# A change to a kernel

A Trainium2 kernel in Tile. Each change is traced through the code before it is run; then its result is given, and at the end why.

## The inputs

From the reference program:

~~~python
D_MODEL = 1024
BATCH = 1
SEQ = 2048
DEPTH = 2
DEC_BATCH = 1
DEC_SEQ = 32
PAST_LEN = 1024
CHUNK = 64
HEAD_DIM = 64
H_A = 8
KV_A = 2
WINDOW_A = 128
N_PREV_A = WINDOW_A // CHUNK
H_B = 8
N_PREV_B = 8
BAND_B = N_PREV_B * CHUNK
MAX_REL = 128
ROPE_THETA = 10000.0
D_LRU = D_MODEL
N_BLOCKS = 16
BLOCK = D_LRU // N_BLOCKS
CONV_W = 4
C_GATE = 8.0
N_AB = (DEPTH + 1) // 2
N_LRU = DEPTH // 2
EPS = 1e-6
PROJ_SIZES = (H_A * HEAD_DIM, KV_A * HEAD_DIM, KV_A * HEAD_DIM, H_A * HEAD_DIM,
              H_B * HEAD_DIM, H_B * HEAD_DIM, H_B * HEAD_DIM, H_B * HEAD_DIM)
IN_AB = sum(PROJ_SIZES)
MIX_AB = (H_A + H_B) * HEAD_DIM
kernel_name = 'hybrid_stream_swa_band_rglru_step'
_drawn_inputs = setup_inputs
def setup_inputs(seed: int = 0) -> dict:
    key = jax.random.key(seed)
    ks = jax.random.split(key, 24)
    wa_rows = min(WINDOW_A, PAST_LEN)
    wb_rows = min(BAND_B, PAST_LEN)
    f32 = jnp.float32
    nrm = lambda k, shape, sc: jax.random.normal(k, shape, f32) * sc
    ac = jax.random.uniform(ks[22], (N_LRU, D_LRU), f32, minval=0.9, maxval=0.999)
    a_base = ac ** (1.0 / C_GATE)
    return {
        'x_prompt': nrm(ks[0], (BATCH, SEQ, D_MODEL), 1.0),
        'x_sample': nrm(ks[1], (DEC_BATCH, DEC_SEQ, D_MODEL), 1.0),
        'cache_a_k': nrm(ks[2], (N_AB, DEC_BATCH, wa_rows, KV_A, HEAD_DIM), 1.0),
        'cache_a_v': nrm(ks[3], (N_AB, DEC_BATCH, wa_rows, KV_A, HEAD_DIM), 1.0),
        'cache_b_k': nrm(ks[4], (N_AB, DEC_BATCH, wb_rows, H_B, HEAD_DIM), 1.0),
        'cache_b_v': nrm(ks[5], (N_AB, DEC_BATCH, wb_rows, H_B, HEAD_DIM), 1.0),
        'state_c_h': nrm(ks[6], (N_LRU, DEC_BATCH, D_LRU), 0.5),
        'state_c_conv': nrm(ks[7], (N_LRU, DEC_BATCH, CONV_W - 1, D_LRU), 1.0),
        'ln_pre': 1.0 + nrm(ks[8], (DEPTH, D_MODEL), 0.05),
        'ln_post': 1.0 + nrm(ks[9], (DEPTH, D_MODEL), 0.05),
        'w_in_ab': nrm(ks[10], (N_AB, D_MODEL, IN_AB), D_MODEL ** -0.5),
        'sinks_a': nrm(ks[11], (N_AB, H_A), 0.5),
        'relpos_b': nrm(ks[12], (N_AB, H_B, 2 * MAX_REL + 1), 0.1),
        'w_out_ab': nrm(ks[13], (N_AB, MIX_AB, D_MODEL), MIX_AB ** -0.5),
        'w_in_c': nrm(ks[14], (N_LRU, D_MODEL, 2 * D_LRU), D_MODEL ** -0.5),
        'conv_c_w': nrm(ks[15], (N_LRU, CONV_W, D_LRU), CONV_W ** -0.5),
        'conv_c_b': nrm(ks[16], (N_LRU, D_LRU), 0.01),
        'gate_c_wa': nrm(ks[17], (N_LRU, N_BLOCKS, BLOCK, BLOCK), BLOCK ** -0.5),
        'gate_c_ba': nrm(ks[18], (N_LRU, D_LRU), 0.01),
        'gate_c_wx': nrm(ks[19], (N_LRU, N_BLOCKS, BLOCK, BLOCK), BLOCK ** -0.5),
        'gate_c_bx': nrm(ks[20], (N_LRU, D_LRU), 0.01),
        'lambda_c': jnp.log(a_base) - jnp.log1p(-a_base),
        'w_out_c': nrm(ks[21], (N_LRU, D_LRU, D_MODEL), D_LRU ** -0.5),
    }
def setup_inputs(seed=0):
    import zlib
    import numpy as np
    out = dict(_drawn_inputs(seed))
    spreads = {}
    factors = {'sinks_a': 8.0, 'gate_c_ba': 23.096, 'gate_c_bx': 8.0}
    for name, (base, spread) in spreads.items():
        noise = np.random.default_rng([zlib.crc32(name.encode()), seed]).standard_normal(out[name].shape)
        drawn = base * np.exp(spread * noise) if base else spread * noise
        out[name] = __import__('jax').numpy.asarray(drawn.astype(out[name].dtype))
    for name, factor in factors.items():
        out[name] = (out[name] * factor).astype(out[name].dtype)
    return out
~~~

## The kernel

This version passes the check below. Parts that the changes do not touch are left out, as marked.

~~~python
from contextlib import ExitStack
import numpy as np
import concourse.bass as bass
import concourse.tile as tile
from concourse import mybir
from concourse._compat import with_exitstack
F32 = mybir.dt.float32
F32R = mybir.dt.float32r
AF = mybir.ActivationFunctionType
OP = mybir.AluOpType
AX = mybir.AxisListType
D = 1024
KT = 8
SEQ = 2048
PAD = 4
DEC = 32
S0 = SEQ + PAD
TOK = S0 + DEC
BLK = 352
T0 = [0, 352, 704, 1056, 1408, 1760]
BW = [352, 352, 352, 352, 352, 324]
NEG = -1.0e30
EPS = 1e-6
BIG = 3.0e38
N0 = 26
NVEC = 14
NWT = 3
CHK = 4
LOOK = {"A": 0.6, "V": 0.6, "G": 0.6, "SP": 1.5, "PE": 0.0}
EPSR = 0.1
PRE = 110.0
PF, PW, PA, PAS, PT = 0, 3, 2, 1, 1.5
VPEN, SPM = 0.0, 0.0
PK, PV = 2, 2
def f32(ap):
    return ap.bitcast(F32)
def _cols(ap):
    n = 1
    for x in ap.shape[1:]:
        n *= x
    return n
class Eng:
    def __init__(self, sch, name, eng):
        self.sch, self.name, self.eng = sch, name, eng
    def __getattr__(self, op):
        fn = getattr(self.eng, op)
        def call(*a, **k):
            k2 = dict(k)
            outs = [k2[x] for x in ("out", "accum_out") if hasattr(k2.get(x), "tensor")]
            aps = [x for x in a if hasattr(x, "tensor")]
            if "out" not in k2:
                outs.append(aps[0])
                aps = aps[1:]
            ins = aps + [v for x, v in k2.items() if x not in ("out", "accum_out") and hasattr(v, "tensor")]
            r = fn(*a, **k)
            self.sch.book(self.name, op, outs, ins, a, k)
            return r
# ... lines 58 to 60 left out
    def __init__(self, eng, ins=(), rings=(), cost=None, func=None):
        self.eng = eng if isinstance(eng, tuple) else (eng,)
        self.ins, self.rings, self.cost, self.func = ins, rings, cost, func
        self.since = None
class Ring:
    def __init__(self, sch, pool, shape, dtype, tag, bufs, halves=False):
        self.sch, self.tag = sch, tag
        ts = [pool.tile(shape, dtype, tag=f"{tag}_{i}", name=f"{tag}_{i}", bufs=1) for i in range(bufs)]
        if halves:
            sch.halves.update(t.tensor.name for t in ts)
            ts = [t[x:x + 64] for t in ts for x in (0, 64)]
        self.idle = [(0.0, i, t) for i, t in enumerate(ts)]
    def when(self, k=0):
        return sorted(x[0] for x in self.idle)[k] if k < len(self.idle) else None
    def get(self):
        x = min(self.idle, key=lambda z: z[:2])
        self.idle.remove(x)
        return x[2]
    def release(self, t):
        n = self.sch.kid(t)
        assert all(self.sch.kid(x[2]) != n for x in self.idle)
        self.idle.append((max(self.sch.w.get(n, 0.0), self.sch.r.get(n, 0.0)), self.sch.n, t))
class Sched:
    def __init__(self):
        self.t = {"PE": 0.0, "A": 0.0, "V": 0.0, "G": 0.0, "SP": 0.0, "DMA": 0.0}
        self.w, self.r, self.key = {}, {}, {}
        self.procs = []
        self.now = 0.0
        self.n = 0
        self.tab = None
        self.halves = set()
    def kid(self, ap):
        n = ap.tensor.name
        return (n, ap.start_partition()) if n in self.halves else n
# ... lines 95 to 147 left out
    def set(self, key, t=None):
        self.key[key] = self.now if t is None else t
    def spawn(self, gen, prio):
        self.n += 1
        p = [prio, self.n, gen, None]
        p[3] = next(gen, None)
        if p[3] is not None:
            self.procs.append(p)
            self.procs.sort(key=lambda q: (q[0], q[1]))
# ... lines 157 to 176 left out
    def pick(self, req):
# ... lines 178 to 182 left out
        best = None
        for i, e in enumerate(req.eng):
            if e == "PE":
                if t <= self.now + EPSR / 2:
# ... lines 187 to 199 left out
    def resume(self, p, e):
        req = p[3]
        tiles = [g.get() for g in req.rings]
        try:
            p[3] = p[2].send((e, tiles) if len(req.eng) > 1 else tiles)
        except StopIteration:
            self.procs.remove(p)
# ... lines 207 to 231 left out
                    if p[3].since is not None:
                        t = max(t, p[3].since + 1.0)
                    nxt = t if nxt is None else min(nxt, t)
                if nxt is None:
                    if until():
                        return
                    raise RuntimeError("stuck: " + "; ".join(
                        f"{p[0]} {p[2].__name__} {p[3].eng} {[x if isinstance(x, tuple) else '' for x in p[3].ins]} "
                        f"{[g.tag for g in p[3].rings if g.when() is None]} line {p[2].gi_frame.f_lineno}" for p in self.procs))
                self.now = max(self.now + 0.01, nxt)
@with_exitstack
def hybrid_kernel(ctx, tc, I, O):
    nc = tc.nc
    sch = Sched()
    V, A, G, PE, SP = [Eng(sch, n, e) for n, e in (("V", nc.vector), ("A", nc.scalar), ("G", nc.gpsimd),
                                                  ("PE", nc.tensor), ("SP", nc.sync))]
    ENG = {"V": V, "A": A, "G": G}
    R, spawn = Req, sch.spawn
    ctx.enter_context(tc.manual_schedule())
    const = ctx.enter_context(tc.tile_pool(name="const", bufs=1))
    dram = ctx.enter_context(tc.tile_pool(name="dram", bufs=1, space=bass.MemoryType.DRAM))
    wp = ctx.enter_context(tc.tile_pool(name="wp", bufs=1))
    hp = ctx.enter_context(tc.tile_pool(name="hp", bufs=1))
    xp = ctx.enter_context(tc.tile_pool(name="xp", bufs=1))
    pacc = ctx.enter_context(tc.tile_pool(name="pacc", bufs=1, space=bass.MemoryType.PSUM))
    pmisc = ctx.enter_context(tc.tile_pool(name="pmisc", bufs=1, space=bass.MemoryType.PSUM))
    def ring(pool, shape, tag, bufs, dtype=F32):
        return Ring(sch, pool, shape, dtype, tag, bufs)
    def dt(name, shape):
        return dram.tile(shape, F32, name=name, tag=name)
    kA, qA = dt("kA", [2, 128, TOK]), dt("qA", [2, 512, TOK])
    kB, qB = dt("kB", [2, 512, TOK]), dt("qB", [2, 512, TOK])
    kAs, kBs = dt("kAs", [2, 128, 160]), dt("kBs", [2, 512, 544])
    vA = dt("vA", [TOK, 2, 128])
    vB = [dt(f"vB{p}", [TOK, 2, 128]) for p in range(4)]
    vAs, vBs = dt("vAs", [160, 2, 128]), dt("vBs", [544, 8, 128])
    oT, zT, x2T = dt("oT", [D, TOK]), dt("zT", [D, TOK]), dt("x2T", [D, TOK])
    WSEQ = []
    for b in range(3):
        WSEQ += [I["w0"][i] for i in range(N0)]
    for b in range(3):
        WSEQ += [I["wo0"][i] for i in range(8)]
    for b in range(3):
        WSEQ += [I["w1"][i] for i in range(16)]
        WSEQ += [I["wo1"][i] for i in range(8)]
    WSEQ += [I["wo1"][i] for i in range(8)]
    wstr = ring(wp, [128, KT, 128], "wst", 2)
    whr, wlr = ring(wp, [128, KT, 128], "wh", NWT, F32R), ring(wp, [128, KT, 128], "wl", NWT, F32R)
    wst, wt = {}, {}
    def w_load():
        for i, src in list(enumerate(WSEQ))[2:]:
            t, = yield R("SP", rings=[wstr])
            SP.dma_start(out=t.rearrange("p k c -> p (k c)"), in_=src)
            wst[i] = t
            sch.set(("wst", i))
    def w_split():
        for i in range(2, len(WSEQ)):
            e, (h, l) = yield R(("A", "V"), [("wst", i), lambda: sch.w.get(wst[i].tensor.name)], [whr, wlr], cost=(0.95, 0.6))
            s = wst.pop(i)
            if e == "A":
                A.copy(h, s)
            else:
                V.tensor_copy(h, s)
            e, _ = yield R(("V", "G"), [h], cost=(1.14, 2.3))
            ENG[e].tensor_tensor(l, s, f32(h), OP.subtract)
            wstr.release(s)
            wt[i] = (h, l)
            sch.set(("W", i), sch.w[l.tensor.name])
    def w_done(i):
        h, l = wt.pop(i)
        whr.release(h)
        wlr.release(l)
    def ct(name, shape, d=F32):
        return const.tile(shape, d, name=name, tag=name)
    vec = ct("vec", [128, NVEC, 8])
    ident = ct("ident", [128, 128])
    ones = ct("ones", [128, 128])
    V.memset(ones, 1.0)
    epsT = ct("epsT", [128, 1])
    V.memset(epsT, EPS)
    warm = ct("warm", [128, 1])
    A.activation(warm, epsT, AF.Sqrt)
    sk = ct("sk", [128, 8])
    nsk = ct("nsk", [128, 8])
    stc = ct("stc", [128, 8, 3])
    amask = ct("amask", [128, 256])
    V.memset(amask, 0.0)
    V.memset(amask[0:64, 192:256], NEG)
    V.memset(amask[64:128, 0:64], NEG)
    hist = ct("hist", [128, 8, 3])
    V.memset(hist, 0.0)
    hcar = ct("hcar", [128, 8])
    V.memset(hcar, 0.0)
    zpad = ct("zpad", [128, 8, PAD])
    V.memset(zpad, 0.0)
    hsmp = ct("hsmp", [128, 8])
    csmp = ct("csmp", [128, 8, 3])
    c4 = ct("c4", [128, 8])
    cm2 = ct("cm2", [128, 8])
    hba = ct("hba", [128, 8])
    hbx = ct("hbx", [128, 8])
    LN_PRE, LN_POST, CW, CB, BA, BX, LAM, H0 = 0, 2, 4, 8, 9, 10, 11, 12
    def late_consts():
        yield R("SP")
        SP.dma_start(out=stc, in_=I["stc"])
        SP.dma_start(out=oT[:, SEQ:S0].rearrange("(k p) t -> p k t", p=128), in_=zpad)
        V.tensor_scalar(hba, vec[:, BA], 0.5, None, OP.mult)
        V.tensor_scalar(hbx, vec[:, BX], 0.5, None, OP.mult)
        lam = vec[:, LAM]
        e, z, z2, q, m = [ct(f"lg{i}", [128, 8]) for i in range(5)]
        yield R("V")
        V.tensor_scalar(e, lam, -1.0, None, OP.mult)
        V.tensor_tensor(e, lam, e, OP.max)
        yield R("A", [e], func="exp")
        A.activation(e, e, AF.Exp, scale=-1.0)
        yield R("V", [e])
        V.tensor_scalar(z, e, 2.0, None, OP.add)
        V.reciprocal(z, z)
        V.tensor_tensor(z, z, e, OP.mult)
        V.tensor_tensor(z2, z, z, OP.mult)
        V.tensor_scalar(q, z2, 1.0 / 19.0, None, OP.mult)
        for n in (17, 15, 13, 11, 9, 7, 5, 3):
            yield R("V", [q])
            V.scalar_tensor_tensor(q, q, 1.0 / n, z2, OP.add, OP.mult)
        yield R("V", [q])
        V.scalar_tensor_tensor(q, q, 1.0, z, OP.add, OP.mult)
        V.tensor_scalar(m, lam, 0.0, None, OP.min)
        V.scalar_tensor_tensor(m, q, -2.0, m, OP.mult, OP.add)
        V.tensor_scalar(c4, m, 4.0, None, OP.mult)
        V.tensor_scalar(cm2, m, -2.0, None, OP.mult)
    RT = [(hp.tile([128, KT, 704], F32R, name="r0h", tag="r0h"), hp.tile([128, KT, 704], F32R, name="r0l", tag="r0l")), None]
    xtr = ring(xp, [128, KT, 176], "xt", 2)
    xrr = ring(xp, [128, KT, 176], "xr", 1)
    sqr = ring(xp, [128, KT // 2, 176], "sq", 1)
    ssr = ring(xp, [128, BLK], "ss", 2)
    rr_ = ring(xp, [128, BLK], "r", 1)
    accr = ring(pacc, [128, 512], "acc", 2)
    psr_ = ring(pmisc, [128, 512], "misc", 1)
    def hk(ri, bi, w):
        h, l = RT[ri]
        o = bi * BLK
        return lambda k: (h[:, k, o:o + w], l[:, k, o:o + w])
    def x_load(xt, src, t0, w):
        SP.dma_start(out=xt[:, :, :w], in_=src[:, t0:t0 + w].rearrange("(k p) t -> p k t", p=128))
    def subs(blk):
        w = BW[blk] // 2
        return [(0, w), (w, w)]
    def cells_of(b):
        return [(bi, T0[2 * b + bi] + off, bi * BLK + off, w) for bi in range(2) for off, w in subs(2 * b + bi)]
    def split_R(xt, w, ri, col, ins=()):
        hh, hl = RT[ri]
        cs = slice(col, col + w)
        yield R("A", [xt] + list(ins))
        A.copy(hh[:, :, cs], xt[:, :, :w])
        th = sch.t["A"] + 0.13
        ends = []
        for ks in (slice(0, 4), slice(4, 8)):
            e, _ = yield R(("V", "G"), [lambda: th], cost=(0.8, 1.63))
            ENG[e].tensor_tensor(hl[:, ks, cs], xt[:, ks, :w], f32(hh[:, ks, cs]), OP.subtract)
            ends.append(sch.t[e] + 0.13)
        return max(ends)
    def norm_ps(ps, parts, w):
        for i, x in enumerate(parts):
            PE.matmul(ps[:, :w], ones, x[:, :w], start=i == 0, stop=i == len(parts) - 1)
    def norm_proc(src, b, gi, ri, key, rings, free=None, after=None, src_ready=(), then=None, blocks=(0, 1)):
        if after is not None:
            yield R("SP", [lambda: after])
        cells = cells_of(b)
        def block(bi, xs):
            cc = cells[2 * bi:2 * bi + 2]
            sa, sb = yield R("A", [xs[0]], [ssr, ssr])
            offs = [0, cc[0][3]]
            tot = cc[0][3] + cc[1][3]
            for x, (_, _, _, w), o in zip(xs, cc, offs):
                for ss, ks in ((sa, slice(0, 4)), (sb, slice(4, 8))):
                    sq, = yield R("A", [x], [sqr])
                    A.activation(sq[:, :, :w], x[:, ks, :w], AF.Square)
                    yield R("V", [sq])
                    V.tensor_reduce(ss[:, o:o + w], sq[:, :, :w].rearrange("p k t -> p t k"), AX.X, OP.add)
                    sqr.release(sq)
            ps, = yield R("PE", [sa, sb], [psr_])
            norm_ps(ps, [sa, sb], tot)
            ssr.release(sa)
            ssr.release(sb)
            r, = yield R("A", [ps], [rr_], func="sqrt")
            A.activation(r[:, :tot], ps[:, :tot], AF.Sqrt, bias=epsT, scale=1.0 / D)
            psr_.release(ps)
            for x, (_, _, _, w), o in zip(xs, cc, offs):
                yield R("V", [r])
                V.reciprocal(r[:, o:o + w], r[:, o:o + w])
                for k0 in (0, 4):
# ... lines 423 to 428 left out
        def load(i, g):
            xs[i], = yield R("SP", src_ready, [g])
            x_load(xs[i], src, cells[i][1], cells[i][3])
        early = len(rings) == len(idx)
        for i, g in zip(idx, rings):
            yield from load(i, g)
        if early:
            for bi in blocks:
                yield from block(bi, [xs[2 * bi], xs[2 * bi + 1]])
        for bi in blocks:
            ii = (2 * bi, 2 * bi + 1)
            if not early:
                if bi == 1:
                    for i, g in zip(ii, rings):
                        yield from load(i, g)
                yield from block(bi, [xs[i] for i in ii])
# ... lines 445 to 451 left out
    def first_block():
        cells = cells_of(0)[:2]
        xs = xtr.get(), xtr.get()
        x_load(xs[0], I["xT"], cells[0][1], 176)
        SP.dma_start(out=vec, in_=I["vec"])
        x_load(xs[1], I["xT"], cells[1][1], 176)
        for i in range(2):
            wst[i] = wstr.get()
            SP.dma_start(out=wst[i].rearrange("p k c -> p (k c)"), in_=WSEQ[i])
        sa, sb, r = ssr.get(), ssr.get(), rr_.get()
        cs = [slice(o, o + w) for _, _, o, w in cells]
        kv = 5
        for i in range(2):
            for ss, ks in ((sa, slice(0, 4)), (sb, slice(4, 8))):
                sq = sqr.get()
                A.activation(sq, xs[i][:, ks], AF.Square)
                V.tensor_reduce(ss[:, cs[i]], sq.rearrange("p k t -> p t k"), AX.X, OP.add)
                sqr.release(sq)
            for k in range(kv, KT):
                G.tensor_scalar(xs[i][:, k], xs[i][:, k], vec[:, LN_PRE, k:k + 1], None, OP.mult)
        hh, hl = RT[0]
        for i in range(2):
            ps = psr_.get()
            norm_ps(ps, [sa[:, cs[i]], sb[:, cs[i]]], 176)
            A.activation(r[:, cs[i]], ps[:, :176], AF.Sqrt, bias=epsT, scale=1.0 / D)
            psr_.release(ps)
        for i in range(2):
            c = cs[i]
            V.reciprocal(r[:, c], r[:, c])
            for k in range(kv):
                V.scalar_tensor_tensor(xs[i][:, k], xs[i][:, k], vec[:, LN_PRE, k:k + 1], r[:, c], OP.mult, OP.mult)
            G.tensor_tensor(xs[i][:, kv:], xs[i][:, kv:], r[:, None, c].to_broadcast([128, KT - kv, 176]), OP.mult)
            A.copy(hh[:, :kv, c], xs[i][:, :kv])
            A.copy(hh[:, kv:, c], xs[i][:, kv:])
            V.tensor_tensor(hl[:, :kv, c], xs[i][:, :kv], f32(hh[:, :kv, c]), OP.subtract)
            G.tensor_tensor(hl[:, kv:, c], xs[i][:, kv:], f32(hh[:, kv:, c]), OP.subtract)
            xtr.release(xs[i])
            h, l = whr.get(), wlr.get()
            A.copy(h, wst[i])
            (G if i == 0 else V).tensor_tensor(l, wst[i], f32(h), OP.subtract)
            wstr.release(wst.pop(i))
            wt[i] = (h, l)
            sch.set(("W", i), sch.w[l.tensor.name])
        ssr.release(sa)
        ssr.release(sb)
        rr_.release(r)
        sch.set((("h", 0), 0), max(sch.t[e] for e in "AVG") + 0.13)
    def y_proc(b, ri, key, free=None, then=None):
# ... lines 500 to 502 left out
        def load():
            _, t0, _, w, k0 = todo[len(cur)]
            x, = yield R("SP", [("o", min(b + 1, 2)), ("z", b)], [xtr])
            for j, src in enumerate((oT, zT)):
                SP.dma_start(out=x[:, 4 * j:4 * j + 4, :w],
                             in_=src[k0 * 128:k0 * 128 + 512, t0:t0 + w].rearrange("(k p) t -> p k t", p=128))
            cur.append(x)
        yield from load()
        for n, (bi, t0, col, w, k0) in enumerate(todo):
            x = cur[n]
            o = x[:, 0:4, :w]
            e, _ = yield R(("V", "G"), [x], cost=(0.8, 1.63))
            ENG[e].tensor_tensor(o, o, x[:, 4:8, :w], OP.mult)
            if n < 7:
                yield from load()
            ks, cs = slice(k0, k0 + 4), slice(col, col + w)
            yield R("A", [x] + ([(free, bi)] if free else []))
            A.copy(hh[:, ks, cs], o)
            th = sch.t["A"] + 0.13
            e, _ = yield R(("V", "G"), [lambda: th], cost=(0.8, 1.63))
            ENG[e].tensor_tensor(hl[:, ks, cs], o, f32(hh[:, ks, cs]), OP.subtract)
            xtr.release(x)
            if n % 4 == 3:
                sch.set((key, bi), max(sch.t["V"], sch.t["G"]) + 0.13)
        if then:
            then()
    def mm_list(Wt, hkf, ks=range(KT)):
        h, l = Wt
        ops = []
        for k in ks:
            hh, hl = hkf(k)
            ops += [(h[:, k], hh), (h[:, k], hl), (l[:, k], hh)]
        return ops
    def mm_run(acc, w, ops, first=True, last=True, o=0, keys=None):
        n = len(ops)
        for i, (a, m) in enumerate(ops):
            if i % CHK == 0 and (i or keys):
                yield R("PE", [keys[i // 3]] if keys else ())
            PE.matmul(acc[:, o:o + w], a, m[:, o:o + w], start=first and i == 0, stop=last and i == n - 1)
    P = ExitStack()
    sp = P.enter_context(tc.tile_pool(name="stg", bufs=1))
    ap = P.enter_context(tc.tile_pool(name="att", bufs=1))
    pS = P.enter_context(tc.tile_pool(name="pS", bufs=1, space=bass.MemoryType.PSUM))
    pT = P.enter_context(tc.tile_pool(name="pT", bufs=1, space=bass.MemoryType.PSUM))
    pO = P.enter_context(tc.tile_pool(name="pO", bufs=1, space=bass.MemoryType.PSUM))
# ... lines 548 to 553 left out
    def ct_done(b, c):
        n, t = ctn.get((b, c), (0, 0.0))
        n, t = n + 1, max(t, sch.dma_end)
        ctn[(b, c)] = (n, t)
    def need(b, cs):
        def f():
            t = 0.0
            for c in cs:
                for x in range(b + 1):
                    n, u = ctn.get((x, c), (0, 0.0))
                    if n < 2:
                        return None
                    t = max(t, u)
            return t
        return f
    def split2(src, w):
        e, (hl,) = yield R(("A", "V"), [src], [srr], cost=(0.36, 0.25))
        hi, lo = hl[:, 0], hl[:, 1]
        if e == "A":
            A.copy(hi[:, :w], src[:, :w])
        else:
            V.tensor_copy(hi[:, :w], src[:, :w])
        e, _ = yield R(("V", "G"), [hi], cost=(0.43, 0.89))
        ENG[e].tensor_tensor(lo[:, :w], src[:, :w], f32(hi[:, :w]), OP.subtract)
        return hl
    def cs_proc(b):
        t, = yield R("SP", rings=[xcr])
        v = []
        for bi in range(2):
            blk = 2 * b + bi
            cst, snt = [t[:, 4 * bi + 2 * x:4 * bi + 2 * x + 2].rearrange("p k t -> p (k t)") for x in range(2)]
            SP.dma_start(out=cst[:, :BW[blk]], in_=I["cos"][:, T0[blk]:T0[blk] + BW[blk]])
            SP.dma_start(out=snt[:, :BW[blk]], in_=I["sin"][:, T0[blk]:T0[blk] + BW[blk]])
            v.append((cst, snt))
        xct[b] = [t, v, 0]
        sch.set(("cs", b), sch.dma_end)
    def cs_use(b):
        xct[b][2] += 1
        if xct[b][2] == 6:
            xcr.release(xct[b][0])
    def fin_ka(b, bi, acc):
# ... lines 595 to 605 left out
        E = ENG[e]
# ... lines 607 to 631 left out
    def fin_v(b, c, bi, acc):
# ... lines 633 to 640 left out
        ps, = yield R("PE", [st], [psr_])
# ... lines 642 to 645 left out
        vst, = yield R("A", [ps], [vsr])
        pvs = [(np_, j0, j1, ps[:np_, j0 * 128:j1 * 128].rearrange("p (j h d) -> p j h d", h=2, d=64))
               for np_, j0, j1 in ((128, 0, 2), (n3, 2, 3))]
        for np_, j0, j1, pv in pvs:
            A.copy(vst[:np_, j0:j1, :, 0:64], pv)
        yield R("V", [vst])
        for np_, j0, j1, pv in pvs:
            V.tensor_tensor(vst[:np_, j0:j1, :, 64:128], pv, f32(vst[:np_, j0:j1, :, 0:64]), OP.subtract)
        if tail:
            vf, vg = yield R("V", [ps], [sr, sr])
# ... lines 656 to 685 left out
    def fin_q1(b, c, bi, acc):
        w = BW[2 * b + bi]
        st, = yield R("A", [acc], [sr])
        A.activation(st[:, :w], acc[:, :w], AF.Copy, scale=0.125)
        accr.release(acc)
        q1s[(b, c, bi)] = st
        sch.set(("q1", b, c, bi), sch.w[st.tensor.name])
# ... lines 693 to 723 left out
    def fin_kq(b, c, bi, acc):
# ... lines 725 to 729 left out
        p = (c - 6) // 3
        rows = slice(p * 128, (p + 1) * 128)
        isk = c % 3 == 0
        hl, = yield R("A", [acc], [srr])
# ... lines 734 to 745 left out
        yield R("SP", [lo])
        SP.dma_start(out=dst[:, rows, sl].rearrange("x r t -> r x t"), in_=f32(hl[:, :, :w]))
        if isk and smp:
            SP.dma_start(out=kBs[:, rows, 512:544].rearrange("x r t -> r x t"), in_=f32(hl[:, :, w - DEC:w]))
        ct_done(b, c)
        if isk and tail:
# ... lines 752 to 754 left out
            yield R("SP", [kf])
            SP.dma_start(out=O["bkp"][rows, o:o + e - a], in_=kf[:, a:e])
            if smp:
                SP.dma_start(out=O["bks"][rows, 480:512], in_=kf[:, w - DEC:w])
            sr.release(kf)
        srr.release(hl)
    zn = {}
    def fin_z(b, c, bi, acc):
        blk = 2 * b + bi
        w, t0 = BW[blk], T0[blk]
        rows = slice((c - 18) * 128, (c - 17) * 128)
        tz, = yield R("A", [acc], [sr], func="exp")
        A.activation(tz[:, :w], acc[:, :w], AF.Tanh, scale=0.5)
# ... lines 768 to 770 left out
        yield R("SP", [tz])
        SP.dma_start(out=zT[rows, t0:t0 + w], in_=tz[:, :w])
        sr.release(tz)
        zn[b] = zn.get(b, 0) + 1
        if zn[b] == 16:
            sch.set(("z", b), sch.dma_end)
    def finish(b, c, bi, acc):
        if c == 0:
            return fin_ka(b, bi, acc)
        if c == 1 or (6 <= c < 18 and c % 3 == 1):
            return fin_v(b, c, bi, acc)
        if c in (2, 4):
            return fin_q1(b, c, bi, acc)
        if c in (3, 5):
            return fin_q2(b, c, bi, acc)
        if c < 18:
            return fin_kq(b, c, bi, acc)
        return fin_z(b, c, bi, acc)
# ... lines 789 to 793 left out
                def then(b=b):
                    spawn(cs_proc(b + 1), 0)
# ... lines 796 to 804 left out
                    w_done(i)
                if c == N0 - 1:
                    sch.set((("P", b), bi), sch.t["PE"])
                if b == 2 and c == 20 and bi == 0:
                    spawn(y_proc(0, 0, ("y", 0), ("P", 2)), 3)
    Sr = ring(pS, [128, 512], "S", 2)
    Tr = ring(pT, [128, 4, 128], "T", 2)
    Or = ring(pO, [128, 512], "O", 1)
    kkr = ring(ap, [128, 1280], "kk", 2, F32R)
    qar, qbr = ring(ap, [128, 1024], "qa", 2, F32R), ring(ap, [128, 1024], "qb", 2, F32R)
    vtr = ring(ap, [128, 10, 128], "vt", 2, F32R)
    bir = ring(ap, [128, 640], "bias", 2)
    ptr = ring(ap, [128, 1024], "pt", 3)
    phr, plr = ring(ap, [128, 10, 128], "ph", 2, F32R), ring(ap, [128, 10, 128], "pl", 2, F32R)
    otr = Ring(sch, ap, [128, 512], F32, "ot", 2, halves=True)
    nmr, smr, rr4 = ring(ap, [128, 4], "nm", 4), ring(ap, [128, 4], "ssm", 4), ring(ap, [128, 4], "rr", 4)
    class Run:
        def __init__(self, need, kq, v, units, bias=None, nb=128):
            self.nb = nb
            self.need, self.kq, self.v, self.units, self.bias = need, kq, v, units, bias
            self.t = {}
            self.nq = self.nv = len(units)
        def q_done(self):
            self.nq -= 1
            if not self.nq:
                for g, n in ((kkr, "kk"), (qar, "qa"), (qbr, "qb")):
                    g.release(self.t[n])
        def b_done(self):
            self.nv2 = getattr(self, "nv2", len(self.units)) - 1
            if not self.nv2:
                bir.release(self.t["bias"])
        def v_done(self, n=1):
            self.nv -= n
            if not self.nv:
                vtr.release(self.t["vt"])
    def kq_proc():
        for n, run in enumerate(runs):
            g = [kkr, qar, qbr] + ([bir] if run.bias is not None else [])
            ts = yield R("SP", [run.need], g)
            run.t.update(zip(("kk", "qa", "qb", "bias"), ts))
            ksrc, nk, qsrc, nq = run.kq
            SP.dma_start(out=f32(run.t["kk"][:, :nk]), in_=ksrc)
            qh, ql = qsrc(0), qsrc(1)
            oh, ol = f32(run.t["qa"][:, :nq]), f32(run.t["qb"][:64, :nq])
            if len(qh.shape) == 3:
                for x, o in ((qh, oh[:64]), (qh, oh[64:]), (ql, ol)):
                    SP.dma_start(out=o.rearrange("p (j n) -> p j n", j=x.shape[1]), in_=x)
            else:
                SP.dma_start(out=oh, in_=qh[None].to_broadcast([2, 64, nq]))
                SP.dma_start(out=ol, in_=ql)
            if run.bias is not None:
                SP.dma_start(out=run.t["bias"][:run.nb], in_=I["rel"][run.bias, :run.nb])
            for u in run.units:
                spawn(u(run), PAS if len(run.units) == 1 else PA)
    def v_proc():
        for n, run in enumerate(runs):
            t, = yield R("SP", [run.need], [vtr])
            run.t["vt"] = t
            run.v(t)
            sch.set(("vt", id(run)), sch.dma_end)
    def soft(run, np_, groups, out, sink=None):
        kq = [run.t["kk"], run.t["qa"], run.t["qb"]]
        ex = [run.t["bias"]] if run.bias is not None else []
        pt = nm = ss = r = None
        left = [len(groups)]
        sch.n += 1
        uid = ("tt", sch.n)
        o0 = 0
        def reduce(ps, pieces, o0):
            yield R("V", [ps] + ex)
            o = 0
            for i, (_, ks, bv, j) in enumerate(pieces):
                n = ks.stop - ks.start
                V.tensor_tensor_reduce(out=pt[:np_, o0 + o:o0 + o + n], in0=ps[:np_, o:o + n], in1=bv, scale=-1.0,
                                       scalar=BIG if sink is None else nsk[:np_, sink + j:sink + j + 1],
                                       op0=OP.add, op1=OP.min, accum_out=nm[:np_, j:j + 1])
                o += n
            Sr.release(ps)
            left[0] -= 1
            if not left[0]:
                if run.bias is not None:
                    run.b_done()
                if sink is None and len(groups) == 2:
                    V.tensor_tensor(nm[:np_, 0:1], nm[:np_, 0:1], nm[:np_, 1:2], OP.min)
                if sink is not None:
                    V.tensor_tensor(r[:np_], sk[:np_, sink:sink + 4], nm[:np_], OP.add)
                sch.set(uid, sch.t["V"] + 0.13)
        for gi, pieces in enumerate(groups):
            if gi:
                ps, = yield R("PE", kq, [Sr])
            else:
                ps, pt, nm, ss, r = yield R("PE", kq, [Sr, ptr, nmr, smr, rr4])
            o = 0
            for qs, ks, _, _ in pieces:
                n = ks.stop - ks.start
                for x, (q, rows) in enumerate(zip(kq[1:], (128, 64))):
                    PE.matmul(ps[:np_, o:o + n], q[:rows, qs], run.t["kk"][:rows, ks], start=x == 0, stop=x == 1)
                o += n
            spawn(reduce(ps, pieces, o0), PT)
            o0 += o
        run.q_done()
        yield R("A", [uid], func="exp")
        for j, (o, n) in enumerate(out):
            x = pt[:np_, o:o + n]
            A.activation(x, x, AF.Exp, bias=nm[:np_, j:j + 1], scale=-1.0, accum_out=ss[:np_, j:j + 1])
        if sink is not None:
            A.activation(r[:np_], r[:np_], AF.Exp)
        yield R("V", [ss, r])
        nj = len(out)
        if sink is not None:
            V.tensor_tensor(r[:np_], r[:np_], ss[:np_], OP.add)
            V.reciprocal(r[:np_, :nj], r[:np_, :nj])
        else:
            V.reciprocal(r[:np_, :nj], ss[:np_, :nj])
        n = sum(x[1] for x in out)
        e, _ = yield R(("V", "G"), [r], cost=(0.06 + n * 0.00053, 0.1 + n * 0.00106))
        for j, (o, w) in enumerate(out):
            x = pt[:np_, o:o + w]
            ENG[e].tensor_scalar(x, x, r[:np_, j:j + 1], 0.5, OP.mult, OP.mult)
        for g, t in ((nmr, nm), (smr, ss), (rr4, r)):
            g.release(t)
        return pt
    def transp(pt, blocks, ph, pl, n0=0):
        for part in blocks:
            psT, = yield R("PE", [pt], [Tr])
            for i, (cols, np_, src_np) in enumerate(part[0]):
                PE.transpose(psT[:np_, i, :src_np], pt[:src_np, cols], ident[:src_np, :src_np])
            if part is blocks[-1]:
                ptr.release(pt)
            yield R("A", [psT])
            A.copy(part[1](ph), part[2](psT))
            yield R("V", [psT, ph])
            V.tensor_tensor(part[1](pl), part[2](psT), f32(part[1](ph)), OP.subtract)
            Tr.release(psT)
    on = {}
    def evac_O(b, ps, n, dst, view=None):
        ot, = yield R("A", [ps], [otr])
        x = ot.start_partition()
        A.copy(ot[:, :n], ps[64 - x:128 - x, :n])
        yield R("V", [ot])
        V.tensor_tensor(ot[:, :n], ps[x:x + 64, :n], ot[:, :n], OP.add)
        Or.release(ps)
        yield R("SP", [ot])
        SP.dma_start(out=dst, in_=view(ot) if view else ot[:, :n])
        otr.release(ot)
        on[b] = on.get(b, 0) + 1
        if on[b] == len(THT[b]) * 2 + len(THT[b]) * 4 + (10 if b == 2 else 0):
            sch.set(("o", b), sch.dma_end)
    def load_v(src, n0):
        return lambda t: SP.dma_start(out=f32(t[:, :n0]), in_=src.rearrange("(m p) d -> p m d", p=128))
    def run_B(b, h, tiles):
        t0, t1 = tiles[0], tiles[-1] + 1
        m0 = max(0, t0 - 4)
        p, j = h // 2, h % 2
        nkt = t1 - m0
        hr = slice(h * 64, h * 64 + 64)
        pair = {}
        def unit(t):
            i = (t - t0) % 2
            nt = min(5, t + 1)
            n = nt * 128
            np_ = 2 if nt == 5 else 1
            pw = n // np_
            def proc(run):
                c0 = (t + 1 - nt - m0) * 128
                b0 = 640 - n
                pt = yield from soft(run, 128, [[(slice((t - t0) * 128, (t - t0 + 1) * 128), slice(c0 + a * pw, c0 + (a + 1) * pw),
                                                  run.t["bias"][:, b0 + a * pw:b0 + (a + 1) * pw], a)] for a in range(np_)], [(0, n)])
                if i == 0:
                    ph, pl = yield R("PE", [pt], [phr, plr])
                    pair[t // 2] = ph, pl
                    sch.set(("pair", id(run), t // 2))
                else:
                    yield R("PE", [pt, ("pair", id(run), t // 2)])
                    ph, pl = pair[t // 2]
                yield from transp(pt, [([(slice((nt - 1 - d) * 128, (nt - d) * 128), 128, 128) for d in range(d0, d1)],
                                        lambda x, d0=d0, d1=d1: x.rearrange("p (d i) c -> p d i c", i=2)[:, d0:d1, i],
                                        lambda x, d0=d0, d1=d1: x[:, :d1 - d0])
                                       for d0, d1 in (((0, 3), (3, nt)) if nt > 3 else ((0, nt),))], ph, pl)
                if i == 0:
                    return
                ta = t - 1
                ms = [ta] + [m for m in range(max(0, ta - 4), t + 1) if m != ta]
                cnt, tot = 0, 2 * len(ms)
                for x in (ph, pl):
                    if x is ph:
                        po, = yield R("PE", [ph, ("vt", id(run))], [Or])
                    else:
                        yield R("PE", [pl])
                    for m in ms:
                        cnt += 1
                        d = ta - m
# ... lines 997 to 1045 left out
    def with_cache(f):
        def g():
            t = f()
            c = sch.key.get(("cache",))
            return None if t is None or c is None else max(t, c)
        return g
# ... lines 1052 to 1054 left out
        def v(t):
            SP.dma_start(out=f32(t[:, :4]), in_=vBs[0:512, h].rearrange("(m p) d -> p m d", p=128))
            SP.dma_start(out=f32(t[:DEC, 4]), in_=vBs[512:544, h])
        def proc(run):
            pt = yield from soft(run, DEC, [[(slice(0, DEC), slice(a * 272, (a + 1) * 272),
                                              run.t["bias"][:DEC, a * 272:(a + 1) * 272], a)] for a in range(2)], [(0, 544)])
            ph, pl = yield R("PE", [pt], [phr, plr])
            yield from transp(pt, [([(slice(m * 128, m * 128 + 128), 128, DEC) for m in range(4)],
                                    lambda x: x[:, 0:4, 0:DEC], lambda x: x[:, 0:4, 0:DEC]),
                                   ([(slice(512, 544), DEC, DEC)], lambda x: x[:DEC, 4, 0:DEC], lambda x: x[:DEC, 0, 0:DEC])], ph, pl)
            k = 0
            for x in (ph, pl):
                if x is ph:
                    po, = yield R("PE", [ph, ("vt", id(run))], [Or])
                else:
                    yield R("PE", [pl])
                for m in range(5):
                    n = 128 if m < 4 else DEC
                    rhs = x[:n, m, 0:DEC]
                    PE.matmul(po[:, :DEC], run.t["vt"][:n, m], rhs, start=k == 0, stop=k == 9)
                    k += 1
            phr.release(ph)
            plr.release(pl)
            run.v_done()
            yield from evac_O(2, po, DEC, oT[512 + h * 64:512 + h * 64 + 64, S0:TOK])
        return Run(with_cache(need(2, (6 + 3 * p, 7 + 3 * p, 8 + 3 * p))),
                   (kBs[:, hr, 0:544], 544, lambda x: qB[x, hr, S0:TOK], DEC), v, [proc], h, DEC)
    def run_As(g):
        def v(t):
            SP.dma_start(out=f32(t[:, 0]), in_=vAs[0:128, g])
            SP.dma_start(out=f32(t[:DEC, 1]), in_=vAs[128:160, g])
        def proc(run):
            pt = yield from soft(run, DEC, [[(slice(j * DEC, (j + 1) * DEC), slice(0, 160), amask[:DEC, 0:160], j) for j in jj]
                                            for jj in ((0, 1), (2, 3))], [(j * 160, 160) for j in range(4)], 4 * g)
            ph, pl = yield R("PE", [pt], [phr, plr])
            yield from transp(pt, [([(slice(j * 160 + o, j * 160 + o + n), n, DEC) for j in range(4)],
                                    lambda x, n=n, s=s: x[:n, s].rearrange("p (j c) -> p j c", j=4),
                                    lambda x, n=n: x[:n, :, 0:DEC]) for o, n, s in ((0, 128, 0), (128, DEC, 4))], ph, pl)
            k = 0
            for x in (ph, pl):
                if x is ph:
                    po, = yield R("PE", [ph, ("vt", id(run))], [Or])
                else:
                    yield R("PE", [pl])
                for n, s, m in ((128, 0, 0), (DEC, 4, 1)):
                    PE.matmul(po[:, :128], run.t["vt"][:n, m], x[:n, s], start=k == 0, stop=k == 3)
                    k += 1
            phr.release(ph)
            plr.release(pl)
            run.v_done()
            yield from evac_O(2, po, 128, oT[g * 256:(g + 1) * 256, S0:TOK].rearrange("(j d) n -> d j n", j=4),
                              lambda ot: ot[:, :128].rearrange("d (j n) -> d j n", j=4))
        return Run(with_cache(need(2, (0, 1, 3 + 2 * g))),
                   (kAs[:, g * 64:g * 64 + 64, 0:160], 160,
                    lambda x: qA[x, g * 256:(g + 1) * 256, S0:TOK].rearrange("(j r) n -> r j n", j=4), 4 * DEC), v, [proc])
    THT = [range(0, 4), range(4, 10), range(10, 16)]
    runs = []
    for b in range(3):
        ts = list(THT[b])
        for g in range(2):
            for t in ts[::2]:
                runs.append(run_A(b, g, t))
            if b == 2:
                runs.append(run_As(g))
        for h in range(8):
            runs.append(run_B(b, h, ts))
            if b == 2 and h:
                runs.append(run_Bs(h - 1))
        if b == 2:
            runs.append(run_Bs(7))
    def cache_proc(after):
        yield R("SP", [lambda: after])
        SP.dma_start(out=O["bks"][:, 0:480], in_=I["cbk"][:, DEC:512])
        SP.dma_start(out=O["bvs"][0:480], in_=I["cbv"][DEC:512])
        SP.dma_start(out=O["aks"][:, 0:96], in_=I["cak"][:, DEC:128])
        SP.dma_start(out=O["avs"][0:96], in_=I["cav"][DEC:128])
        jobs = []
        for i in range(4):
            rows = slice(i * 128, i * 128 + 128)
            for j in range(2):
                cs, hs = slice(j * 256, j * 256 + 256), slice(j * 4, j * 4 + 4)
                jobs.append((I["cbk"][rows, cs], 256, lambda x, rows=rows, cs=cs: kBs[x, rows, cs], None))
                jobs.append((I["cbv"][rows, cs], 256, lambda x, rows=rows, hs=hs: vBs[rows, hs, x * 64:x * 64 + 64], 4))
        jobs.append((I["cak"], 128, lambda x: kAs[x, :, 0:128], None))
        jobs.append((I["cav"], 128, lambda x: vAs[0:128, :, x * 64:x * 64 + 64], 2))
        for src, n, dst, hd in jobs:
            t, = yield R("SP", rings=[sr])
            SP.dma_start(out=t[:, :n], in_=src)
            hl = yield from split2(t, n)
            sr.release(t)
            yield R("SP", [hl])
            for x in range(2):
                s_ = f32(hl[:, x, :n])
                SP.dma_start(out=dst(x), in_=s_ if hd is None else s_.rearrange("p (h d) -> p h d", h=hd))
            srr.release(hl)
        sch.set(("cache",), sch.dma_end)
        return
    first_block()
    SP.dma_start(out=ident, in_=I["ident"])
    SP.dma_start(out=sk, in_=I["sk"])
    V.tensor_scalar(nsk, sk, -1.0, None, OP.mult)
    def first_rest():
        yield from norm_proc(I["xT"], 0, LN_PRE, 0, ("h", 0), [xtr, xtr], blocks=(1,))
    sch.now = sch.t["PE"]
    spawn(w_load(), PW)
    spawn(w_split(), PW)
    spawn(first_rest(), 0)
    spawn(cs_proc(0), 0)
    spawn(kq_proc(), PK)
    spawn(v_proc(), PV)
    spawn(dense_P(), 9)
    spawn(late_consts(), 4)
    spawn(cache_proc(sch.now + 150.0), 4)
    weights = ("w_load", "w_split")
    sch.run(lambda: all(p[2].__name__ in weights for p in sch.procs))
    P.close()
    Q = ctx.enter_context(ExitStack())
    ry = Q.enter_context(tc.tile_pool(name="ry", bufs=1, reuse_waits="tile"))
    mp = Q.enter_context(tc.tile_pool(name="mp", bufs=1, reuse_waits="tile"))
    cp = Q.enter_context(tc.tile_pool(name="cp", bufs=1, reuse_waits="tile"))
    pac3 = Q.enter_context(tc.tile_pool(name="pac3", bufs=1, space=bass.MemoryType.PSUM))
    pg2 = Q.enter_context(tc.tile_pool(name="pg2", bufs=1, space=bass.MemoryType.PSUM))
    RT[1] = (ry.tile([128, KT, 704], F32R, name="r1h", tag="r1h"), ry.tile([128, KT, 704], F32R, name="r1l", tag="r1l"))
    W3 = [704, 704, 676]
    ac3 = ring(pac3, [128, 512], "acc3", 1)
    ac3.idle += accr.idle
    gr = [ring(pg2, [128, 2, 512], f"g{x}", 1) for x in range(2)]
    mr, sar, r2r = ring(mp, [128, KT, BLK], "m", 2), ring(mp, [128, BLK], "sacc", 2), ring(mp, [128, BLK], "r", 1)
    tzr = ring(cp, [128, BLK], "tz", 2)
    x2n = {}
    class Out:
        def __init__(self, b, bi, residual, gi, dst, final):
            self.b, self.bi, self.residual, self.gi, self.dst, self.final = b, bi, residual, gi, dst, final
            self.m = self.sa = None
            self.n, self.left = 0, 2 if final and bi == 1 else 1
    def fin_out(S, c, acc, rel, cs):
        if c == 0:
            S.m, S.sa = yield R("A", [acc], [mr, sar])
            sch.set(("m", id(S)))
        else:
            yield R("A", [acc, ("m", id(S))])
        A.activation(S.m[:, c, cs], acc[:, cs], AF.Copy, scale=vec[:, S.gi, c:c + 1])
        if c == 0:
            A.activation(S.sa[:, cs], acc[:, cs], AF.Square)
            rel()
            sch.set(("sa", id(S)))
            return
        s2, = yield R("A", [acc], [tzr])
        A.activation(s2[:, cs], acc[:, cs], AF.Square)
        rel()
        if c < 7:
            e, _ = yield R(("G", "V"), [s2, ("sa", id(S))], cost=(0.89, 0.43))
            ENG[e].tensor_tensor(S.sa[:, cs], S.sa[:, cs], s2[:, cs], OP.add)
            tzr.release(s2)
            S.n += 1
            if S.n == 6:
                sch.set(("sum", id(S)), sch.t[e] + 0.13)
            return
        blk = 2 * S.b + S.bi
        m, half = S.m, S.final and S.bi == 1
        pieces = [(o, sw) for o, sw in subs(blk) if cs.start <= o < cs.stop]
        xg = xtr if S.final else xrr
        ps, = yield R("PE", [s2, ("sum", id(S))], [psr_])
        norm_ps(ps, [S.sa[:, cs], s2[:, cs]], cs.stop - cs.start)
        tzr.release(s2)
        rg = rr_ if half and cs.start else r2r
        r, = yield R("A", [ps], [rg], func="sqrt")
        A.activation(r[:, cs], ps[:, :cs.stop - cs.start], AF.Sqrt, bias=epsT, scale=1.0 / D)
        psr_.release(ps)
        for o, sw in pieces:
            cc = slice(o, o + sw)
            yield R("V", [r])
            V.reciprocal(r[:, cc], r[:, cc])
            parts = (slice(0, 5), slice(5, 8))
            for ks in parts:
                nk = ks.stop - ks.start
                e, _ = yield R(("V", "G"), [r], cost=(0.2 * nk, 0.42 * nk))
                ENG[e].tensor_tensor(m[:, ks, cc], m[:, ks, cc], r[:, None, cc].to_broadcast([128, nk, sw]), OP.mult)
            for ks in parts:
                nk = ks.stop - ks.start
                e, _ = yield R(("V", "G"), [m, lambda o=o: S.xk.get(o)], cost=(0.2 * nk, 0.42 * nk))
                xt = S.xt[o]
                ENG[e].tensor_tensor(m[:, ks, cc], m[:, ks, cc], xt[:, ks, :sw], OP.add)
            yield R("SP", [m])
            SP.dma_start(out=S.dst[:, T0[blk] + o:T0[blk] + o + sw].rearrange("(k p) t -> p k t", p=128), in_=m[:, :, cc])
            S.xg.release(xt)
            x2n[S.dst is x2T, S.b] = x2n.get((S.dst is x2T, S.b), 0) + 1
            if x2n[S.dst is x2T, S.b] == 4:
                sch.set(("x2" if S.dst is x2T else "y2", S.b), sch.dma_end)
        rg.release(r)
        S.left -= 1
        if not S.left:
            mr.release(m)
            sar.release(S.sa)
    def res_load(S):
        S.xg = xtr if S.final else xrr
        S.xt, S.xk = {}, {}
        for o, sw in subs(2 * S.b + S.bi):
            xt, = yield R("SP", rings=[S.xg])
            x_load(xt, S.residual, T0[2 * S.b + S.bi] + o, sw)
            S.xt[o] = xt
            S.xk[o] = sch.dma_end
    class Twice:
        def __init__(self, g, t):
            self.g, self.t, self.n = g, t, 0
        def __call__(self):
            self.n += 1
            if self.n == 2:
                self.g.release(self.t)
    def out_part(b, base, ri, residual, gi, dst, ykey, late=False, late_m=False, final=False):
# ... lines 1265 to 1268 left out
        pre = []
        for n, (c, bi, wi) in enumerate(order):
            w = BW[2 * b + bi]
            if late_m and c < 2:
# ... lines 1273 to 1330 left out
    def in_part(b, base, ri, yi):
# ... lines 1332 to 1381 left out
            def act_ps(out, p, *a, **k):
                if b < 2:
                    A.activation(out[:, :704].rearrange("p (a c) -> p a c", a=2), p[:, :, :BLK], *a, **k)
                else:
                    A.activation(out[:, 0:BLK], p[:, 0, :BLK], *a, **k)
                    A.activation(out[:, BLK:Wd], p[:, 1, :BW[5]], *a, **k)
# ... lines 1388 to 1447 left out
        order = order[:-1] + [("x", 7), ("z", 5), ("z", 6), ("z", 7)]
        for wi, (kind, c) in enumerate(order):
            for bi in range(2):
                w = BW[2 * b + bi]
# ... lines 1452 to 1459 left out
        def y2():
            spawn(y_proc(2, 0, ("y", 2), ("O", base), then=n0), 3)
        def n0():
            spawn(norm_proc(x2T, 0, LN_PRE + 1, 1, (1, 0), [xtr, xtr], free=("O", base + 8), src_ready=[("x2", 0)]), 3)
# ... lines 1464 to 1495 left out
def _wtiles(w, cols):
    return np.ascontiguousarray(np.stack(
        [w[:, c].reshape(8, 128, 128).transpose(1, 0, 2).reshape(128, 1024) for c in cols]))
def _layout(inputs):
# ... lines 1500 to 1511 left out
    for c in range(8):
        for x, nm in enumerate(("gate_c_wa", "gate_c_wx")):
            for j in range(2):
                gw[c, j * 64:j * 64 + 64, x, j * 64:j * 64 + 64] = a[nm][0, 2 * c + j]
# ... lines 1516 to 1528 left out
    cos = np.tile(np.cos(ang).astype(f), (4, 1))
    sin = np.tile(np.sin(ang).astype(f), (4, 1))
# ... lines 1531 to 1546 left out
_OUTS = {"yT": (1024, TOK), "akp": (128, 128), "avp": (128, 128), "bkp": (512, 512), "bvp": (512, 512),
         "aks": (128, 128), "avs": (128, 128), "bks": (512, 512), "bvs": (512, 512),
         "chp": (128, 8), "chs": (128, 8), "ccp": (128, 8, 3), "ccs": (128, 8, 3)}
def kernel(**inputs):
# ... lines 1551 to 1554 left out
    I = {n: nc.dram_tensor(n + "_in", v.shape, mybir.dt.from_np(v.dtype), kind="ExternalInput").ap()
         for n, v in arrays.items()}
    O = {n: nc.dram_tensor(n + "_out", s, F32, kind="ExternalOutput").ap() for n, s in _OUTS.items()}
# ... lines 1558 to 1563 left out
    def kT(x, h, n):
        return c(x.reshape(h, 64, n).transpose(2, 0, 1))[None, None]
    def vv(x, h, n):
        return c(x.reshape(n, h, 64))[None, None]
    def ch(x):
        return c(x.T.reshape(1, 1, 1024))
    def cc(x):
        return c(x.transpose(2, 1, 0).reshape(1, 1, 3, 1024))
# ... lines 1572 to 1577 left out
~~~

## The check

Each version is built for the chip and then run in the instruction-level simulator with its race detector on. The run must end, and the outputs must be finite and agree with the reference within bounds. A version can fail by a data race, a semaphore race, a deadlock, NaN or inf, wrong values, a read of memory that it has not written, or a refusal by the build. The simulator fills memory that was never written with NaN and refuses most reads of bytes that still belong to an earlier tile. Tile gives a tile its slot at its first write; tiles of one tag take their slots in the order in which the code first writes them, while other ready work may be reordered; a deadlock over slots is found when the kernel is built. The race detector takes semaphore waits and drains, with what follows from them, as order. Queue order serves between TensorE's matmuls and transposes, except in the row-tile case below; on another engine it does not order a compute instruction's write after an earlier compute instruction's read, whatever the distance. It also counts as data races, when nothing orders them, two engines on one PSUM bank and 32-partition quadrant, reads included; two matmuls from different row tiles of one tiling mode into one bank and quadrant; and two Pool instructions in which different Q7 cores both read or both write the same 16 partitions, the cores being counted from each operand's start partition. A wait on an engine's compute instruction covers its earlier compute instructions. Most reads of SBUF or PSUM bytes last written under another tensor's name are refused, padding included.

## Change 1, to the kernel above

~~~diff
--- before.py
+++ after.py
@@ -324,6 +324,8 @@
     V.memset(hcar, 0.0)
     zpad = ct("zpad", [128, 8, PAD])
     V.memset(zpad, 0.0)
+    zrow = ct("zrow", [128, 1])
+    V.memset(zrow, 0.0)
     hsmp = ct("hsmp", [128, 8])
     csmp = ct("csmp", [128, 8, 3])
     c4 = ct("c4", [128, 8])
@@ -897,8 +899,8 @@
             o = 0
             for qs, ks, _, _ in pieces:
                 n = ks.stop - ks.start
-                for x, (q, rows) in enumerate(zip(kq[1:], (128, 64))):
-                    PE.matmul(ps[:np_, o:o + n], q[:rows, qs], run.t["kk"][:rows, ks], start=x == 0, stop=x == 1)
+                for x, q in enumerate(kq[1:]):
+                    PE.matmul(ps[:np_, o:o + n], q[:, qs], run.t["kk"][:, ks], start=x == 0, stop=x == 1)
                 o += n
             spawn(reduce(ps, pieces, o0), PT)
             o0 += o
@@ -1150,6 +1152,8 @@
         sch.set(("cache",), sch.dma_end)
         return
     first_block()
+    for x in qbr.idle:
+        V.tensor_copy(x[2][64:128], zrow[64:128].to_broadcast([64, 1024]))
     SP.dma_start(out=ident, in_=I["ident"])
     SP.dma_start(out=sk, in_=I["sk"])
     V.tensor_scalar(nsk, sk, -1.0, None, OP.mult)
~~~

### Trace

1. The hunks in order.
   - Const hunk: adds tile `zrow` [128, 1] F32 under its own tag, written by `V.memset(zrow, 0.0)`.
   - `soft` hunk: the second score matmul takes `q[:, qs]` and `run.t["kk"][:, ks]` over 128 rows where it took `[:64]`. `ps`, its columns, and `start`/`stop` stay.
   - After `first_block()`: for each entry of `qbr.idle`, a VectorE copy of `zrow[64:128]` broadcast to [64, 1024] goes into rows 64:128 of that qb tile.

2. Names. `zrow` is written in the const section, long before its read. `qbr` is created with `ring(ap, [128, 1024], "qb", 2, F32R)` ahead of the `first_block()` call. `Ring.idle` holds `(0.0, i, t)`, so `x[2]` is the tile: trip 0 gives qb_0 and trip 1 gives qb_1. `kq_proc` is spawned later, so both tiles are still idle and none is missed. The loop only iterates; it neither takes nor releases a tile.

3. Operand legality of the copy. Output is SBUF, partitions 64..127, F32R, 1024 columns. Input is SBUF, partitions 64..127, F32, one element repeated 1024 times. Both start in the same quadrant, and there is only one tensor input, so the two-input quadrant hazard does not arise. `V.tensor_copy(h, s)` already makes the F32 to F32R conversion. For `Eng`, the first AP is the output and the second the input, both positional, as the wrapper expects. The body of `book` is left out; `tensor_copy` already passes through it in `w_split`.

4. Do the zeros survive? Each ring entry is one `pool.tile` object, made once with `bufs=1` and its own tag. `get` and `release` only move it in a Python list, so no new tile takes its slot while `P` is open. The later writer of qb is `ol = f32(run.t["qb"][:64, :nq])`. In the 3-D branch `ol` receives `ql`; in the other branch, `SP.dma_start(out=ol, in_=ql)`. Both stay in rows 0..63. First run, a middle one reusing qb_0, and the last `run_Bs(7)` with nq = 32 all leave rows 64..127 zero.

5. Are all 1024 columns covered? The copy spans the whole width, so any `qs` accepted by the tile has zeros below. For `run_Bs`, `qs` is 0:32. For `run_As`, j = 3 gives 96:128. `run_A` and part of `run_B` are left out, but no slice can exceed the tile width.

6. Is kk finite in rows 64..127 under every `ks`? The x = 0 matmul already used 128 rows with the same `ks`. The load `f32(run.t["kk"][:, :nk])` from `kBs[:, hr, 0:544]` supplies 2 × 64 = 128 rows: hi above, lo below. Thus the second product becomes q_lo·k_hi + 0·k_lo, and finite k_lo contributes zero. Had those rows held NaN, x = 0 would have carried it already.

7. Arithmetic of the group. x = 0 contributes q_hi·k_hi + q_hi·k_lo with start true; x = 1 adds q_lo·k_hi with stop true. Output remains `ps[:np_, o:o+n]`, one bank, with n at most 512 under the tile shape. K changes from 64 to 128, so both matmuls now use the full row extent; no different-row-tile pair is introduced here.

8. Ordering. The copies precede every qb DMA and matmul in program order. Tile records VectorE's write to rows 64:128 and the DMA's write to rows 0:64, and the matmul's operand overlaps both, so it gets waits for both. The next qb DMA touches rows the previous matmul reads, hence its release wait remains. `zrow` memset to copy is a same-engine read after write. The Trainium skill (VectorE: DVE Perf Modes) says DRAIN alone does not make that safe; Tile's generated dependency on the shared `zrow` bytes does.

9. Does the Python scheduler stick? The two copies advance `sch.t["V"]` by a few microseconds at most and record a write time for qb. No key, ring count or `Req` is altered. `pick`, `avail` and `book` are partly hidden; choices may shift between engines, but each request still has the same producer.

10. Space and scope. `zrow` costs at most 32 bytes per partition after padding. The stg shapes are left out, so the total cannot be formed; growth is small. The new enclosing-scope `x` replaces no value read by a printed closure; printed uses bind their own `x`.

11. Weighing. The riskiest new access is the matmul read of qb rows 64..127. It closes on `V.tensor_copy(x[2][64:128], ...)` running over both ring tiles before `kq_proc`, with `[:64]` limiting every later writer. What remains is the unseen space total and scheduler bodies. The forecast is a pass.

Verdict before the run: it passes the check (chance of passing: 90 in 100).

### Result

The version passed the check.

## Why change 1 passed

A near version read memory that it had not written, or went out of bounds:

~~~text
RuntimeError: Attempt to read data for sbuf tensor qb_0_176 (id: 57) accessed memory that's partially uninitialized
~~~

From that version to this one:

~~~diff
--- before.py
+++ after.py
@@ -325,4 +325,6 @@
     zpad = ct("zpad", [128, 8, PAD])
     V.memset(zpad, 0.0)
+    zrow = ct("zrow", [128, 1])
+    V.memset(zrow, 0.0)
     hsmp = ct("hsmp", [128, 8])
     csmp = ct("csmp", [128, 8, 3])
@@ -1151,4 +1153,6 @@
         return
     first_block()
+    for x in qbr.idle:
+        V.tensor_copy(x[2][64:128], zrow[64:128].to_broadcast([64, 1024]))
     SP.dma_start(out=ident, in_=I["ident"])
     SP.dma_start(out=sk, in_=I["sk"])
~~~

The place most likely to break is the second score matmul in `soft`. It now reads `q[:, qs]` from the qb tile over all 128 rows. The DMA that loads qb still fills `f32(run.t["qb"][:64, :nq])`, so rows 64 to 127 have no other printed writer.

The near version has the widened matmul but neither `zrow` nor the loop over `qbr.idle`. Its message names `qb_0_176` as "partially uninitialized". That fits those upper rows of the first qb tile; the reading instruction is likely the first such matmul, which the message does not name.

In this version `V.tensor_copy(x[2][64:128], zrow[64:128].to_broadcast([64, 1024]))` runs for both ring tiles, across their whole width, before `spawn(kq_proc(), PK)`. `Ring` creates each tile once, and `get` and `release` hand the same object back, so the zeros stay under the name that is read.

The values also hold. The added rows contribute 0 times the lower half of kk. That half is finite, because `SP.dma_start(out=f32(run.t["kk"][:, :nk]), in_=ksrc)` fills 128 rows and the first matmul already read them. The deciding rule, that most reads of unwritten bytes are refused, comes from the check and the message.

The trace in hindsight. The forecast was right. Step 4 decided it, with steps 2 and 5: every idle qb tile is zeroed at full width, and later loads stay in rows 0 to 63. Step 6 closed the other factor, kk. Step 8 rests partly on the builder's dependency tracking, step 5 on `run_A` and `run_B` slices that are partly left out, step 9 on the unprinted parts of `pick`, `avail` and `book`, and step 10 on a space total that cannot be formed. The pass settles the space, the build's acceptance of the F32 to F32R broadcast copy, and the ordering of `zrow` under the simulator's race detector. The chip was not run.

To carry over. When a matmul is widened to rows that the operand's load does not fill, and the added rows are to contribute zero, check that every tile of the ring gets zeros there before its first read, that no later writer touches them, and that the other operand's rows are finite.
